# A change to a kernel

A Trainium2 kernel in raw Bass. Each change is traced through the code before it is run; then its result is given, and at the end why.

## The inputs

From the reference program:

~~~python
D_MODEL = 1024
BATCH = 1
SEQ = 256
DEPTH = 2
DEC_BATCH = 8
DEC_SEQ = 1
PAST_LEN = 2048
PAGE_SIZE = 128
N_EVEN = (DEPTH + 1) // 2
N_ODD = DEPTH // 2
ALPHA = (2 * DEPTH) ** 0.25
BETA = (8 * DEPTH) ** -0.25
LN_EPS = 1e-5
MIX_WIDTH = D_MODEL
A_HEADS = 4
A_DK = 128
A_DV = 128
A_WIDTH = A_HEADS * A_DV
A_CHUNK = 64
B_WIDTH = MIX_WIDTH - A_WIDTH
POOL_SIZES = (2, 4, 8, 16)
B_GROUPS = len(POOL_SIZES)
B_GW = B_WIDTH // B_GROUPS
POOL_CTX = max(POOL_SIZES) - 1
IN_A_WIDTH = 2 * A_HEADS * A_DK + 2 * A_WIDTH + B_WIDTH
C_HEADS = 16
C_KV_HEADS = 2
C_GROUP = C_HEADS // C_KV_HEADS
C_HD = 64
WINDOW = 128
C_SCALE = C_HD ** -0.5
IN_C_WIDTH = (C_HEADS + 2 * C_KV_HEADS) * C_HD
N_MEM = 256
M_HEADS = 4
M_HD = D_MODEL // M_HEADS
M_SCALE = M_HD ** -0.5
PEER_HEADS = 8
N_KEYS = 128
N_EXPERTS = N_KEYS * N_KEYS
PEER_DQ = 256
PEER_TOPK = 16
PEER_BLOCK = 128
kernel_name = 'hybrid_hgrn2_pool_swa_peer_step'
F32 = jnp.float32
~~~

The reference program's inputs, by name, type and shape:

~~~text
x_prompt: float32 [1, 256, 1024]
x_sample: float32 [8, 1, 1024]
mem_prompt: float32 [1, 256, 1024]
state_hgrn: float32 [1, 8, 4, 128, 128]
state_pool: float32 [1, 8, 15, 512]
cache_swa_k: float32 [1, 8, 128, 2, 64]
cache_swa_v: float32 [1, 8, 128, 2, 64]
cache_mem_k: float32 [2, 8, 256, 4, 256]
cache_mem_v: float32 [2, 8, 256, 4, 256]
w_in_a: float32 [1, 1024, 2560]
hgrn_gamma: float32 [2, 512]
hgrn_norm_g: float32 [1, 512]
pool_w: float32 [1, 4, 128, 128]
pool_scale: float32 [1, 512]
w_out_a: float32 [1, 1024, 1024]
w_in_c: float32 [1, 1024, 1280]
attn_sinks: float32 [1, 16]
w_out_c: float32 [1, 1024, 1024]
mem_wq: float32 [2, 1024, 1024]
mem_wkv: float32 [2, 1024, 2048]
mem_wo: float32 [2, 1024, 1024]
peer_wq: float32 [2, 1024, 2048]
peer_subkeys: float32 [2, 8, 2, 128, 128]
peer_u: float32 [2, 16384, 1024]
peer_v: float32 [2, 16384, 1024]
ln_g: float32 [2, 3, 1024]
ln_b: float32 [2, 3, 1024]
~~~

## The kernel

This version passes the check below. Parts that the changes do not touch are left out, as marked.

~~~python
from contextlib import ExitStack
import concourse.bass as bass
from concourse import mybir
F32 = mybir.dt.float32
F32R = mybir.dt.float32r
U32 = mybir.dt.uint32
ALU = mybir.AluOpType
ACT = mybir.ActivationFunctionType
AX = mybir.AxisListType.X
P = 128
D = 1024
DC = D // P
TP = 256
# ... lines 14 to 20 left out
BLK = 16
# ... lines 22 to 32 left out
NKEYS = 128
LOWEST = -3.0e38
SLOTS = 4
HC = DC // 2
KEYS_LATER = 3
C_ID, C_ONE, C_MEAN, C_HEAD, C_IOTA = (n * P for n in range(5))
# ... lines 39 to 44 left out
        step = Step(nc, io, top)
# ... lines 46 to 60 left out
class Step:
    def __init__(self, nc, io, top):
        self.nc, self.io = nc, io
        self.sb = lambda name, shape, dt=F32, ctx=top: ctx.enter_context(nc.sbuf_tensor(name, shape, dt))
        self.ring, self.ring_lo = self.pair("slab_ring", [P, SLOTS, D], "slab_ring_lo", [P, SLOTS, DC, P])
# ... lines 66 to 80 left out
        self.u_split = nc.alloc_semaphore("u_half_slab_split")
# ... lines 82 to 104 left out
    def pair(self, name, shape, name_r, shape_r, ctx=None):
# ... lines 106 to 113 left out
    ones = property(lambda s: s.const[:, C_ONE:C_ONE + P])
# ... lines 115 to 153 left out
    def slab(self, n):
        return self.ring[:, n % SLOTS, :].rearrange("p (c m) -> p c m", c=DC)
# ... lines 156 to 171 left out
    def load_constants(self):
        nc, io = self.nc, self.io
        x_ready = [self.sem(f"x_half_loaded{g}") for g in range(2)]
        with nc.Block("constants", no_gpsimd_drain=True) as block:
# ... lines 176 to 190 left out
            def _(act):
                for g, cs in enumerate(halves):
                    act.wait_ge(x_ready[g], 16)
                    nc.scalar.activation(xh[:, cs], self.x[:, cs], ACT.Copy).then_inc(x_split, 1)
# ... lines 195 to 213 left out
def split_high(step, act, n):
    nc, k = step.nc, step.split_number[n]
    step.wait_slab(act, n)
    for g in range(2):
# ... lines 218 to 223 left out
        nc.scalar.activation(step.slab_hi[:, (k + 1) % 2, cs], step.slab(n)[:, cs], ACT.Copy).then_inc(step.slab_hi_ready, 1)
def split_low(step, engine, n, halves):
    nc, k = step.nc, step.split_number[n]
    for g in halves:
        cs = slice(g * HC, (g + 1) * HC)
        engine.wait_ge(step.slab_hi_ready, 2 * k + g + 1)
        (nc.gpsimd if engine is nc.gpsimd else nc.vector).tensor_tensor(
            step.ring_lo[:, n % SLOTS, cs], step.slab(n)[:, cs], step.slab_hi[:, (k + 1) % 2, cs].bitcast(F32),
            ALU.subtract).then_inc(step.slab_lo_ready[g], 1)
def slabs_split(step, pool, n, halves=(0,)):
    for g in halves:
        pool.wait_ge(step.slab_lo_ready[g], step.split_number[n] + 1)
def product(step, pe, n, bank, s_part=None, operand=None, width=T, between=None):
# ... lines 237 to 240 left out
    for c in range(DC):
        if c % HC == 0:
            pe.wait_ge(step.slab_lo_ready[c // HC], k + 1)
# ... lines 244 to 247 left out
        last = nc.tensor.matmul(out, wl[:, c, :], xh[:, c, :], start=False, stop=(c == DC - 1))
# ... lines 249 to 255 left out
class Fold:
    def __init__(self, step, layer, which, count, room):
        self.step, self.layer, self.which, self.count = step, layer, which, count
# ... lines 259 to 282 left out
        self.read = step.sem(f"query_chunk_read_{tag}")
        self.corrected = step.sem(f"query_chunk_corrected_{tag}")
    bank = staticmethod(lambda k: (k + 3) % QUERY_BANKS)
# ... lines 286 to 290 left out
        step, nc = self.step, self.step.nc
# ... lines 292 to 313 left out
    def scalar(self, act, result, scale, after):
        step, nc = self.step, self.step.nc
        hi = step.operand[0]
        split_high(step, act, self.base)
        for c in range(DC):
            nc.scalar.activation(hi[:, c, :], step.mixed[:, c, :], ACT.Copy).then_inc(self.mixed_hi, 1)
        nc.scalar.activation(step.later[:, 0, :, T:TX], step.ln[:, self.sub].rearrange("p w c -> p c w"),
                             ACT.Copy).then_inc(self.mixed_hi, 1)
# ... lines 322 to 330 left out
        def columns(k):
            act.wait_ge(step.product_done, step.product_count(self.query + k))
            nc.scalar.activation(self.columns[:, k, :], step.ps[:, self.bank(k), T:TX], ACT.Copy,
# ... lines 334 to 364 left out
    def vector(self, dve, result, scale, after):
        step, nc = self.step, self.step.nc
        hi, lo = step.operand
        for c in range(DC):
            dve.wait_ge(self.mixed_hi, c + 1)
            nc.vector.tensor_tensor(lo[:, c, :], step.mixed[:, c, :], hi[:, c, :].bitcast(F32),
                                    ALU.subtract).then_inc(self.mixed_lo, 1)
            if c == HC - 1:
                split_low(step, dve, self.base, (1,))
        dve.wait_ge(self.mixed_hi, DC + 1)
        nc.vector.tensor_tensor(step.later[:, 1, :, T:TX], step.ln[:, self.sub].rearrange("p w c -> p c w"),
                                step.later[:, 0, :, T:TX].bitcast(F32), ALU.subtract)
        split_low(step, dve, self.base + 1, (1,))
        scaled = lambda j: (dve.wait_ge(self.scaled_hi, j + 1),
                            nc.vector.scalar_tensor_tensor(out=step.later[:, 1, j, 0:T], in0=step.x[:, j, :], scalar=self.g(j),
                                                           in1=step.later[:, 0, j, 0:T].bitcast(F32), op0=ALU.mult,
                                                           op1=ALU.subtract).then_inc(self.scaled_lo, 1))
# ... lines 382 to 393 left out
        for j in range(DC):
            nc.vector.tensor_tensor(step.x[:, j, :], step.x[:, j, :], mean, ALU.subtract).then_inc(self.centred, 1)
# ... lines 396 to 425 left out
        step, nc = self.step, self.step.nc
# ... lines 427 to 465 left out
def out_and_peer_query(step, layer, big, qT, keys, keys_ready):
    nc, io = step.nc, step.io
    NQ = 2 * PH
    L = f"_{layer}"
    flat = big[:].rearrange("p n t -> p (n t)")
    fold = Fold(step, layer, 1, NQ, flat)
    step.rstd = flat[:, 16 * T:17 * T]
    xh, xl = step.operand
    result = lambda k: qT[:, k, :]
    with nc.Block(f"out_cross_{layer}", no_gpsimd_drain=True) as block:
# ... lines 476 to 488 left out
        def _(act):
            def normed(n):
                j = n - 1
                if 0 <= j < DC:
# ... lines 493 to 496 left out
                    nc.scalar.activation(xh[:, j, :], step.x[:, j, :], ACT.Copy).then_inc(s_xh, 1)
            fold.scalar(act, result, 1.0, normed)
        @block.vector
        def _(dve):
            def scaled_and_low(n):
# ... lines 502 to 504 left out
                if 0 <= j < DC:
                    dve.wait_ge(s_xh, j + 1)
                    nc.vector.tensor_tensor(xl[:, j, :], step.x[:, j, :], xh[:, j, :].bitcast(F32), ALU.subtract)
# ... lines 508 to 512 left out
def memory_product(step, pe, n, k, mem, bank, s_read, early=2):
# ... lines 514 to 517 left out
    w = step.slab(n)
# ... lines 519 to 528 left out
def memory_copy(step, act, n, k, bank, s_read):
    nc = step.nc
    act.wait_ge(step.product_done, step.product_count(n))
    if k < DC:
        nc.scalar.activation(step.mem_k[:, k, :], step.ps[:, bank, 0:NMEM], ACT.Copy).then_inc(s_read, 1)
    else:
        out = step.mem_v[:, :, (k - DC) * P:(k - DC + 1) * P]
        nc.scalar.activation(out, step.ps[:, bank, 0:NMEM].rearrange("p (m f) -> p m f", m=NMEM // P),
                             ACT.Copy).then_inc(s_read, 1)
class MemoryProducts:
    def __init__(self, step, layer, base, mem, bank):
        self.step, self.base, self.mem, self.bank_of = step, base, mem, bank
        self.values_T = None
        self.read = step.sem(f"memory_chunk_copied{layer}")
# ... lines 543 to 559 left out
    def copy(self, act, k):
        step, nc = self.step, self.step.nc
        act.wait_ge(step.product_done, step.product_count(self.base + k))
        if k < DC:
            nc.scalar.activation(step.mem_k[:, k, :], self.bank(k)[:, 0:NMEM], ACT.Copy).then_inc(self.read, 1)
        else:
            nc.scalar.activation(self.values_T[:, k % 2, :], self.bank(k)[:, 0:NMEM], ACT.Copy).then_inc(self.copied, 1)
    def copy_transposed(self, act, k):
        if k < DC:
            return
        step, nc = self.step, self.step.nc
        act.wait_ge(self.turned, k - DC + 1)
        out = step.mem_v[:, :, (k - DC) * P:(k - DC + 1) * P]
        nc.scalar.activation(out, self.bank(k)[:, NMEM:2 * NMEM].rearrange("p (m f) -> p m f", m=NMEM // P),
                             ACT.Copy).then_inc(self.read, 1)
def hgrn_pool_mixer(step, layer):
# ... lines 576 to 579 left out
    with ExitStack() as ctx:
        def sb(name, shape, c=ctx, dt=F32):
            return step.sb(name, shape, dt, ctx=c)
# ... lines 583 to 604 left out
        with ExitStack() as c1, nc.Block("mixer_in", no_gpsimd_drain=True) as block:
# ... lines 606 to 637 left out
            def _(act):
# ... lines 639 to 642 left out
                for j, what in enumerate(order):
# ... lines 644 to 651 left out
                    elif what == "i":
                        nc.scalar.activation(vi[:, h * TP:(h + 1) * TP], bank[:, 0:TP], ACT.Copy)
                        nc.scalar.activation(vi[:, NP + h * TS:NP + (h + 1) * TS], bank[:, TP:T],
                                             ACT.Copy).then_inc(s_cp, 1)
                    else:
                        nc.scalar.activation(u_ext[:, h, CTX:CTX + TP], bank[:, 0:TP], ACT.Copy)
                        nc.scalar.activation(s_ext[:, h, :, CTX], bank[:, TP:T], ACT.Copy).then_inc(s_cp, 1)
            @block.vector
            def _(dve):
# ... lines 661 to 663 left out
                link(nc.vector.tensor_tensor(lbt[:, 1:3, :], gam[:], lbt[:, 0:1, :].to_broadcast([P, 2, H4]),
                                             ALU.subtract))
# ... lines 666 to 671 left out
                for j, what in enumerate(order):
                    if j + 2 < 20:
                        split_low(step, dve, base + j + 2, (1,))
                    if j >= N_SIG:
                        continue
                    dve.wait_ge(s_sig, j + 2)
                    h, sj = j % 4, sig[:, j % 2, :]
                    for lo, hi, a, b in ((0, TP, h * TP, (h + 1) * TP), (TP, T, NP + h * TS, NP + (h + 1) * TS)):
                        if what == "f":
                            last = nc.vector.tensor_scalar(fg[:, a:b], sj[:, lo:hi], oml[:, h:h + 1], lb[:, h:h + 1],
                                                           ALU.mult, ALU.add)
                        else:
                            dst = qs if what == "q" else sg
                            last = nc.vector.tensor_tensor(dst[:, a:b], sj[:, lo:hi], ps[:, j % 4, lo:hi], ALU.mult)
# ... lines 686 to 688 left out
        with ExitStack() as ctx2:
# ... lines 690 to 706 left out
            with ExitStack() as c1, nc.Block("mixer_lags", no_gpsimd_drain=True) as block:
# ... lines 708 to 727 left out
                HALF = NP // BLK // 2
# ... lines 729 to 733 left out
                def _(pe):
                    def spread(k):
# ... lines 736 to 740 left out
                        nc.tensor.matmul(ps[:, 6, :], step.ones,
# ... lines 742 to 755 left out
                    for j in range(BLK):
# ... lines 757 to 759 left out
                        for half in range(2):
                            w = HALF * LAG[j]
                            last = nc.tensor.matmul(ps[:, 2 * (j % 2) + half, 0:w], step.ones,
# ... lines 763 to 784 left out
                def _(pool):
# ... lines 786 to 790 left out
                    def decay_state(quarter):
                        cs = slice(quarter * NS // 4, (quarter + 1) * NS // 4)
# ... lines 793 to 797 left out
                    for part in range(2):
                        cs = slice(part * NS // 2, (part + 1) * NS // 2)
# ... lines 800 to 822 left out
                def _(dve):
# ... lines 824 to 827 left out
                    for h in range(H4):
                        cols = slice(h * TP, (h + 1) * TP)
# ... lines 830 to 835 left out
                    nc.vector.tensor_tensor(blocks(kd[:]), ends, cb, ALU.subtract).then_inc(s_kd, 1)
# ... lines 837 to 841 left out
                    def difference(j):
                        if j >= 3:
                            dve.wait_ge(s_pr, j - 1)
                        nc.vector.tensor_tensor(packed(dif, j), cb[:, :, j:], cb[:, :, :LAG[j]],
                                                ALU.subtract).then_inc(s_dif, 1)
# ... lines 847 to 891 left out
            with ExitStack() as c1, nc.Block("mixer_chain", no_gpsimd_drain=True) as block:
# ... lines 893 to 920 left out
                def _(pe):
                    def transposes(tile):
# ... lines 923 to 925 left out
                        for which, src in enumerate((kd, vi)):
                            for h in range(H4):
                                cols = slice(h * TP + tile * P, h * TP + (tile + 1) * P)
# ... lines 929 to 969 left out
                def _(act):
                    def evict(g):
                        first = P if g == 0 else 0
# ... lines 973 to 975 left out
                        nc.scalar.activation(inter[:, g % 2, first:], ps[:, 2 + g % 2, first:], ACT.Copy).then_inc(s_ev, 1)
                    for n in range(NBLK):
# ... lines 978 to 980 left out
                        nc.scalar.activation(tok_k[:, n % 2, :], ps[:, 5, :], ACT.Copy,
# ... lines 982 to 985 left out
                    nc.scalar.activation(rows_s[:], ps[:, 7, 0:P], ACT.Copy).then_inc(s_sr, 1)
                    evict(QUADS - 1)
                @block.vector
                def _(dve):
                    def add_inter(g):
                        first = 1 if g == 0 else 0
                        dve.wait_ge(s_iT, g + 1)
                        y = ps[:, 2 + g % 2, :].rearrange("p (n h t) -> p h n t", n=4, h=H4)[:, :, first:, 0:BLK]
                        o = out_h[:, 0:NP].rearrange("p (h n t) -> p h n t", h=H4, t=BLK)[:, :, 4 * g + first:4 * g + 4, :]
                        nc.vector.tensor_tensor(o, o, y, ALU.add).then_inc(s_ia, 1)
                    for n in range(NBLK):
# ... lines 997 to 999 left out
                        for h in range(H4):
# ... lines 1001 to 1003 left out
                            else:
# ... lines 1005 to 1007 left out
                                end = h * TP + (n + 1) * BLK - 1
                                ins = nc.vector.scalar_tensor_tensor(
                                    out=state[:, (n + 1) % 3, h, :], in0=state[:, n % 3, h, :],
                                    scalar=ecum[:, end:end + 1], in1=ps[:, n % 2, h * P:(h + 1) * P],
# ... lines 1012 to 1020 left out
        with ExitStack() as c1, nc.Block("mixer_gate", no_gpsimd_drain=True) as block:
# ... lines 1022 to 1037 left out
            def _(pool):
                src, first = u_ext, 0
                for lev in range(H4):
                    shift = 1 << lev
                    first += shift
# ... lines 1043 to 1045 left out
                    nc.gpsimd.tensor_tensor(dst[:, lev:, first:], src[:, lev:, first:],
                                            src[:, lev:, first - shift:CTX + TP - shift], ALU.add).then_inc(s_win, 1)
# ... lines 1048 to 1051 left out
                nc.gpsimd.tensor_tensor(pooled[:, :, 0:TP], pooled[:, :, 0:TP], u_ext[:, :, CTX:],
                                        ALU.subtract).then_inc(s_pool, 1)
# ... lines 1054 to 1065 left out
            def _(act):
# ... lines 1067 to 1071 left out
                for g in range(H4):
                    act.wait_ge(s_py, g + 1)
                    nc.scalar.activation(step.mixed[:, H4 + g, :], ps[:, 4 + g, 0:T], ACT.Copy, scale=psc[:, g:g + 1])
            @block.vector
            def _(dve):
# ... lines 1077 to 1081 left out
                nc.vector.tensor_tensor(pooled[:, :, TP:T], sums[:], s_ext[:, :, :, CTX],
                                        ALU.subtract).then_inc(s_pool, 1)
# ... lines 1084 to 1086 left out
                for h in range(H4):
                    for lo, hi, a, b in ((0, TP, h * TP, (h + 1) * TP), (TP, T, NP + h * TS, NP + (h + 1) * TS)):
                        nc.vector.scalar_tensor_tensor(out=step.mixed[:, h, lo:hi], in0=out_h[:, a:b],
                                                       scalar=ng[:, h:h + 1], in1=sg[:, a:b],
                                                       op0=ALU.mult, op1=ALU.mult)
def window_mixer(step, layer):
    nc, io, ps = step.nc, step.io, step.ps
    base = step.used
    with ExitStack() as ctx:
        def sb(name, shape, c=ctx, dt=F32):
            return step.sb(name, shape, dt, ctx=c)
# ... lines 1098 to 1104 left out
        mem, mem_lo = step.pair("memory_T1", [P, DC, NMEM], "memory_lo1", [P, DC, NMEM], ctx)
        mem_hi = sb("memory_hi1", [P, DC, NMEM], ctx, F32R)
# ... lines 1107 to 1115 left out
        with nc.Block("window_in", no_gpsimd_drain=True) as block:
# ... lines 1117 to 1130 left out
            def _(dve):
                for j in range(1, 14):
                    split_low(step, dve, base + j, (1,))
                    if j >= 10:
                        cs = slice(2 * (j - 10), 2 * (j - 9))
                        dve.wait_ge(s_mh, j - 9)
                        nc.vector.tensor_tensor(mem_lo[:, cs], mem[:, cs], mem_hi[:, cs].bitcast(F32), ALU.subtract)
# ... lines 1138 to 1144 left out
            def _(act):
                split_high(step, act, base + 1)
                for j in range(12):
                    split_high(step, act, base + j + 2)
                    if j >= 8:
                        cs = slice(2 * (j - 8), 2 * (j - 7))
                        act.wait_ge(late, 32)
                        nc.scalar.activation(mem_hi[:, cs], mem[:, cs], ACT.Copy).then_inc(s_mh, 1)
                    act.wait_ge(step.product_done, step.product_count(base + j))
                    if j < 8:
                        ins = nc.scalar.activation(step.q[:, j, :], ps[:, j % 4, 0:T], ACT.Copy, scale=HD ** -0.5)
                    elif j < 10:
                        ins = nc.scalar.activation(kT[:, j - 8, :], ps[:, j % 4, 0:T], ACT.Copy)
                    else:
                        ins = nc.scalar.activation(v_T[:, j - 10, :], ps[:, j % 4, 0:T], ACT.Copy)
# ... lines 1160 to 1162 left out
        with ExitStack() as c1, nc.Block("window_prompt", no_gpsimd_drain=True) as block:
# ... lines 1164 to 1184 left out
            def _(pool):
# ... lines 1186 to 1190 left out
                for e in range(2):
                    rows = slice(e * HD, (e + 1) * HD)
# ... lines 1193 to 1210 left out
            def _(pe):
                def scores(h):
                    e, j, kv = h % 2, h // 2, h // (HEADS_C // KV)
                    rows = slice(e * HD, (e + 1) * HD)
# ... lines 1215 to 1257 left out
            def _(dve):
# ... lines 1259 to 1261 left out
                def head_scores(h):
# ... lines 1263 to 1268 left out
                    for t, (lo, hi) in enumerate(QK):
                        last = nc.vector.tensor_reduce(neg[:, b, t:t + 1], sc[:, b, lo:hi], AX, ALU.max, negate=True)
                    link(last)
                    nc.vector.tensor_scalar(neg[:, b, :], neg[:, b, :], nsnk[:, h:h + 1], None, ALU.min).then_inc(s_m, 1)
                def head_rest(h):
# ... lines 1274 to 1277 left out
                    for t, (lo, hi) in enumerate(QK):
                        last = nc.vector.tensor_scalar(sc[:, b, lo:hi], sc[:, b, lo:hi], den[:, b, t:t + 1], None, ALU.mult)
                    last.then_inc(s_p, 1)
                def head_out(h):
                    e = h % 2
                    rows = slice(e * HD, (e + 1) * HD)
# ... lines 1284 to 1297 left out
            def _(act):
                def head_exp(h):
# ... lines 1300 to 1303 left out
                    for t, (lo, hi) in enumerate(QK):
                        nc.scalar.activation(sc[:, b, lo:hi], sc[:, b, lo:hi], ACT.Exp, bias=neg[:, b, t:t + 1],
                                             accum_out=den[:, b, t:t + 1])
                    nc.scalar.activation(esk[:, b, :], neg[:, b, :], ACT.Exp, bias=snk[:, h:h + 1]).then_inc(s_e, 1)
                def head_copy(h):
# ... lines 1309 to 1311 left out
                    nc.scalar.activation(pt[:, h % 2, :], ps[:, 2 + h % 2, 0:3 * P], ACT.Copy).then_inc(s_pt, 1)
                for h in range(HEADS_C):
                    head_exp(h)
                    if h == 0:
                        for kv in range(KV):
                            act.wait_ge(s_vT, kv + 1)
                            nc.scalar.activation(vt[:, :, kv, :], ps[:, 4 + kv, 0:TP].rearrange("p (a b) -> p a b", a=2),
                                                 ACT.Copy).then_inc(s_vc, 1)
                            nc.scalar.activation(vs[:, kv, :], ps[0:TS, 4 + kv, TP:TP + P], ACT.Copy).then_inc(s_vc, 1)
# ... lines 1321 to 1330 left out
        with ExitStack() as c1, nc.Block("window_sample", no_gpsimd_drain=True) as block:
# ... lines 1332 to 1374 left out
            def _(act):
# ... lines 1376 to 1381 left out
                nc.scalar.activation(own, ps[:, 2, 0:P].rearrange("p (a w r) -> p a w r", w=4, r=8), ACT.Copy).then_inc(s_pc, 1)
                act.wait_ge(s_o, 1)
                nc.scalar.activation(rows_o[:], ps[:, 3, 0:P], ACT.Copy).then_inc(s_or, 1)
            @block.vector
            def _(dve):
# ... lines 1387 to 1397 left out
                for e in range(2):
                    rows = slice(e * HD, (e + 1) * HD)
                    nc.vector.tensor_copy(dst[rows, :, :, TP:T], o[rows, :, e])
def cross_attention(step, layer):
    nc, io, ps = step.nc, step.io, step.ps
    base = step.used
    L = f"_{layer}"
    ck, cv = step.cache
    NR = P // MH
    with ExitStack() as ctx:
        own = step.own[:, 0:TS * MH * 2 * NR]
        own_row = bass.AP(step.own, 0, [step.own[:].ap[0], [MH * 2 * NR + 1, TS], [2 * NR, MH], [NR, 2]])
        with ExitStack() as c1, nc.Block("cross_attention" + L, no_gpsimd_drain=True) as block:
# ... lines 1411 to 1413 left out
            sm = step.sb("cross_small" + L, [P, 2, 2, 2], ctx=c1)
            ss = step.sb("cross_sample_p" + L, [P, NMEM], ctx=c1)
            ssm = step.sb("cross_sample_small" + L, [P, 2], ctx=c1)
# ... lines 1417 to 1534 left out
            def _(act):
# ... lines 1536 to 1543 left out
                def head_copy(h):
# ... lines 1545 to 1547 left out
                    nc.scalar.activation(pt[:, h % 2].rearrange("p a b -> p (a b)"), ps[:, 2 + h % 2, :],
                                         ACT.Copy).then_inc(s_pt, 1)
                act.wait_ge(s_zero, 1)
                nc.scalar.activation(own_row, step.q[:, :, TP:T].rearrange("p (h c) b -> p b h c", h=MH),
                                     ACT.Copy).then_inc(s_sq, 1)
# ... lines 1553 to 1563 left out
                nc.scalar.activation(own_row, ps[:, 7, 256:512].rearrange("p (c h r) -> p r h c", c=2, h=MH)[:, 0:TS],
                                     ACT.Copy).then_inc(s_sy, 1)
                head_copy(3)
                act.wait_ge(s_vs, 1)
                nc.scalar.activation(ss[:], ps[:, 6, 0:MHD], ACT.Copy).then_inc(s_so, 1)
# ... lines 1569 to 1609 left out
def peer(step, layer):
    nc, io, ps = step.nc, step.io, step.ps
    L = f"_{layer}"
    with ExitStack() as ctx:
        big = step.sb("expert_activations" + L, [P, NKEYS, T], ctx=ctx)
        rows = step.sb("decoded_expert_rows" + L, [P, 2, TOPK // 2], U32, ctx=ctx)
        gates = step.sb("decoded_gates" + L, [P, TOPK // 2], ctx=ctx)
        flat = big[:].rearrange("p n t -> p (n t)")
        end = NKEYS * T
        qT = flat[:, end - 2 * PH * T:].rearrange("p (k t) -> p k t", t=T)
        scratch = flat[:, end - 2 * PH * T - 8192:end - 2 * PH * T]
        keys_ready = step.sem("subkeys_ready" + L)
        out_and_peer_query(step, layer, big, qT, scratch[:, 0:2 * PH * P], keys_ready)
        peer_up(step, layer, big, qT, scratch, keys_ready, rows, gates)
        peer_down(step, layer, big, rows, gates)
PLAIN = 48
# ... lines 1626 to 1631 stand in the diff
def groups_after(n):
    return range(groups_before(n), groups_before(n + 1))
def peer_up(step, layer, big, qT, scratch, keys_ready, row_index, row_gate):
    nc, io, ps = step.nc, step.io, step.ps
    L = f"_{layer}"
    base = step.used
    ub = step.slabs[base][1]
    keys = scratch[:, 0:2 * PH * P].rearrange("p (k n) -> p k n", n=P)
# ... lines 1640 to 1649 left out
    NB = 3
    GBANKS = 6
    with ExitStack() as c1, nc.Block("peer_up" + L, no_gpsimd_drain=True) as block:
        hi = step.sb("u_hi" + L, [P, 4, HC, P], F32R, ctx=c1)
        pick = step.sb("selections" + L, [P, 3, 3, P], ctx=c1)
        pick_s = step.sb("decoded_selections" + L, [P, 3, TOPK], ctx=c1)
        row_f = step.sb("decoded_rows_float" + L, [P, 2, TOPK], ctx=c1)
        token_of = step.sb("decoded_token" + L, [P, TS], ctx=c1)[:]
        rows2 = step.sb("one_hot_rows" + L, [P, 2, GROUP, P], ctx=c1)
        cols2 = step.sb("one_hot_columns" + L, [P, 2, GROUP, P], ctx=c1)
        den = step.sb("gate_sums" + L, [P, 3, PH], ctx=c1)
        late = pick[:].rearrange("p a b n -> p (a b n)")
        rows = [rows2[:, 0], rows2[:, 1], late[:, 0:GROUP * P].rearrange("p (k n) -> p k n", k=GROUP)]
        cols = [cols2[:, 0], cols2[:, 1], late[:, GROUP * P:2 * GROUP * P].rearrange("p (k n) -> p k n", k=GROUP)]
        s_hi = step.sem("u_hi_ready" + L)
        s_g = step.sem("up_product_read" + L)
        s_sc = step.sem("routing_scores_ready" + L)
        s_sr = step.sem("routing_scores_read" + L)
        s_pad = step.sem("decoded_queries_placed" + L)
        s_rt = step.sem("routing_done" + L)
        s_e = step.sem("gate_exp_ready" + L)
        s_w = step.sem("gates_ready" + L)
# ... lines 1672 to 1682 left out
        def _(sp):
            with sp.Fori(1, NKEYS // SLOTS) as i:
                for s in range(SLOTS):
                    sp.wait_ge(step.u_product, half_done(SLOTS * i + s - SLOTS, 1))
                    sp.dma_start(step.ring[:, s, :], io["u"][layer * P + SLOTS * i + s]).then_inc(step.slab_ready[s], 16)
            step.loaded = base + NKEYS
            step.load_until(sp, base + NKEYS + SLOTS)
        def ready(i):
# ... lines 1691 to 1706 stand in the diff
            def scores(t):
                a, b = TILES[t]
                if t:
                    pe.wait_ge(s_sr, t)
                else:
                    pe.wait_ge(keys_ready, 16)
                for k in range(2 * PH):
                    last = nc.tensor.matmul(ps[0:b - a, 2 + k // 4, (k % 4) * P:(k % 4 + 1) * P], qT[:, k, a:b], keys[:, k, :],
                                            start=True, stop=True)
                last.then_inc(s_sc, 1)
            def decoded_scores():
                pe.wait_ge(s_sr, 2)
                pe.wait_ge(s_pad, 1)
                for q in range(2):
                    for m in range(4):
                        for group in range(4):
                            k = 2 * (4 * (group % 2) + m) + q
# ... lines 1724 to 1730 stand in the diff
                for g in range(2):
                    pe.wait_ge(step.u_split, 2 * (ub + SLOTS * i + s) + g + 1)
# ... lines 1733 to 1738 stand in the diff
                                                stop=(c == DC - 1))
                    last.then_inc(step.u_product, 1)
            def transposes(t):
                a, b = TILES[t]
                pe.wait_ge(s_w, t + 1)
                for w in range(3):
                    last = nc.tensor.transpose(ps[:, 2 + t, w * P:w * P + b - a], pick[0:b - a, t, w, :],
# ... lines 1746 to 1758 left out
            for s in range(SLOTS):
                up(0, s, True)
            for t, (first, end) in enumerate(((SLOTS, 8), (8, 28), (28, PLAIN))):
                if t == 1:
                    scores(1)
                elif t == 2:
                    decoded_scores()
                with pe.Fori(first // SLOTS, end // SLOTS) as i:
# ... lines 1767 to 1773 stand in the diff
                for g in groups_after(n):
# ... lines 1775 to 1787 stand in the diff
            def gelu_in_parts(n):
                gated = GROUP * groups_before(n)
                if gated == 0:
                    gelu(n // SLOTS, n % SLOTS)
                    return
                bank, kth = ps[:, n % 2, :], n - FIRST_GATED
                act.wait_ge(step.u_product, half_done(n, 1))
# ... lines 1795 to 1798 left out
            def store_gates(n, g):
                act.wait_ge(s_gp, g + 1)
                nc.scalar.activation(big[:, n + 1:NKEYS, g * GROUP:(g + 1) * GROUP],
                                     ps[:, 2 + g % GBANKS, :].rearrange("p (k n) -> p n k", k=GROUP)[:, n + 1:NKEYS, :],
                                     ACT.Copy).then_inc(s_gc, 1)
            def one_hot_columns(g):
# ... lines 1805 to 1811 left out
                nc.scalar.activation(cols[g % NB], cols[g % NB], ACT.Relu, scale=-1.0,
                                     bias=step.ones[:, 0:1]).then_inc(s_c, 1)
            nc.scalar.preload_act_table(ACT.Gelu_apprx_tanh)
            for s in range(2):
                for g in range(2):
                    high(0, s, g, first=True)
            with act.Fori(0, PLAIN // SLOTS) as i:
                for s in range(SLOTS):
                    ahead = (i, s + 2) if s < 2 else (i + 1, s - 2)
                    high(*ahead, 0)
                    gelu(i, s)
                    high(*ahead, 1)
            act.wait_ge(s_rt, 3)
            for w in (pick[:, 0, 2, :], pick[:, 1, 2, :], pick_s[:, 2, :]):
                nc.scalar.activation(w, w, ACT.Exp).then_inc(s_e, 1)
# ... lines 1827 to 1836 stand in the diff
                for g in groups_after(n):
                    store_gates(n, g)
                    if g % 2 == 0 and g + NB < GROUPS:
                        one_hot_columns(g + NB)
        @block.vector
        def _(dve):
            link = lambda ins, wait=True: step.link(dve, "vector", ins, wait)
            rest = take(2 * PH * P).rearrange("p (k n) -> p k n", n=P)
# ... lines 1845 to 1853 left out
            def route(t, heads, score, chosen):
                NQ, H = 2 * heads, slice(0, heads)
# ... lines 1856 to 1890 left out
                nc.vector.tensor_tensor(chosen(2).rearrange("p (h n) -> p h n", h=heads), best[:, H],
                                        best[:, H, 0:1].to_broadcast([P, heads, TOPK]), ALU.subtract)
# ... lines 1893 to 1923 left out
            link(nc.vector.scalar_tensor_tensor(out=row_f[:, 0, :], in0=pick_s[:, 1, :], scalar=float(NKEYS), in1=pick_s[:, 0, :],
                                                op0=ALU.mult, op1=ALU.add))
            link(nc.vector.scalar_tensor_tensor(out=row_f[:, 1, :], in0=pick_s[:, 0, :], scalar=float(NKEYS), in1=pick_s[:, 1, :],
                                                op0=ALU.mult, op1=ALU.add))
            link(nc.vector.tensor_scalar(row_f[:, 1, :], row_f[:, 1, :], float(TS), token, ALU.mult, ALU.add))
            if layer:
                link(nc.vector.tensor_scalar(row_f[:, 0, :], row_f[:, 0, :], float(layer * NKEYS * NKEYS), None, ALU.add))
            dve.wait_ge(s_w, 3)
            for r in range(2):
                lanes, some = slice(64 * r, 64 * r + 64), slice(8 * r, 8 * r + 8)
                nc.vector.tensor_copy(row_index[lanes], row_f[lanes, :, some])
                nc.vector.tensor_copy(row_gate[lanes, :], pick_s[lanes, 2, some])
# ... lines 1936 to 1940 left out
            def one_hots(g):
# ... lines 1942 to 1948 left out
                for k in range(GROUP):
                    token = slice(g * GROUP + k, g * GROUP + k + 1)
# ... lines 1951 to 1960 left out
            for n in range(PLAIN, NKEYS):
# ... lines 1962 to 1970 left out
    step.used += NKEYS
FIRST_GATED = next(n for n in range(NKEYS) if groups_before(n))
OWN_AT, VALUES_AT, SUM_FROM, UNROLLED = 10, (12, 18), 22, 32
def peer_down(step, layer, big, row_index, row_gate):
    nc, io, ps = step.nc, step.io, step.ps
    L = f"_{layer}"
    base = step.used
    vb = step.slabs[base][1]
    HALF = D // 2
# ... lines 1980 to 1982 left out
    dense = room[:, 0:NKEYS * TS]
# ... lines 1984 to 1993 left out
    with ExitStack() as c1, nc.Block("peer_down" + L, no_gpsimd_drain=True) as block:
        hi, lo = (part[:].rearrange("p c t -> p (c t)")[:, 0:4 * HALF].rearrange("p (b f) -> p b f", b=4)
                  for part in step.operand)
        wh = step.sb("w_hi" + L, [P, 2, TP], F32R, ctx=c1)
        wl = step.sb("w_lo" + L, [P, 2, TP], F32R, ctx=c1)
        got = step.sb("gathered_rows" + L, [P, NB, D], ctx=c1)
        s_hi = step.sem("v_hi_ready" + L)
# ... lines 2001 to 2023 left out
        def _(sp):
            sp.wait_ge(s_dense, 1)
            sp.dma_start(step.hidden, dense).then_inc(s_out, 16)
            with sp.Fori(1, NKEYS // SLOTS) as i:
# ... lines 2028 to 2030 left out
            step.loaded = base + NKEYS
            step.load_until(sp, base + NKEYS + SLOTS)
# ... lines 2033 to 2051 left out
        def _(act):
            def high(i, s, first):
                n = SLOTS * i + s
                act.wait_ge(step.slab_ready[s], 16 * (base // SLOTS + 1) + 16 * i)
                for g in range(2):
                    if not (first and s < 2):
                        act.wait_ge(s_y, 2 * n + g - 3)
                    if g:
                        nc.scalar.activation(wh[:, s % 2, :], big[:, n, 0:TP], ACT.Copy).then_inc(s_wh, 1)
                    nc.scalar.activation(hi[:, (2 * s + g) % 4, :], step.ring[:, s, g * HALF:(g + 1) * HALF],
                                         ACT.Copy).then_inc(s_hi, 1)
            nc.scalar.activation(dense.rearrange("p (n t) -> p n t", t=TS), big[:, :, TP:T], ACT.Copy).then_inc(s_dense, 1)
            for n in range(UNROLLED):
                high(n // SLOTS, n % SLOTS, n < SLOTS)
                if n == SUM_FROM:
                    act.wait_ge(s_val, NG // NB)
                    for g in range(2):
                        nc.scalar.activation(got[:, 0, g * HALF:(g + 1) * HALF], ps[:, 6 + g, :], ACT.Copy).then_inc(s_part, 1)
                for r in range(6):
                    if n == TOKENS_AT[r] + 1:
# ... lines 2072 to 2074 left out
                        nc.scalar.activation(z[t][:, g * HALF:(g + 1) * HALF], ps[0:b - a, 5, :], ACT.Copy).then_inc(s_xc, 1)
# ... lines 2076 to 2079 left out
            with act.Fori(UNROLLED // SLOTS, NKEYS // SLOTS) as i:
                for s in range(SLOTS):
                    high(i, s, False)
        @block.vector
        def _(dve):
            def low(i, s):
                n = SLOTS * i + s
                for g in range(2):
                    if g:
                        dve.wait_ge(s_wh, n + 1)
                        nc.vector.tensor_tensor(wl[:, s % 2, :], big[:, n, 0:TP], wh[:, s % 2, :].bitcast(F32),
                                                ALU.subtract).then_inc(s_wl, 1)
                    dve.wait_ge(s_hi, 2 * n + g + 1)
                    buf = (2 * s + g) % 4
                    nc.vector.tensor_tensor(lo[:, buf, :], step.ring[:, s, g * HALF:(g + 1) * HALF],
                                            hi[:, buf, :].bitcast(F32), ALU.subtract).then_inc(step.v_split, 1)
            for n in range(UNROLLED):
# ... lines 2097 to 2121 left out
                if n == UNROLLED - 1:
                    dve.wait_ge(s_std, 1)
                    link(nc.vector.reciprocal(std, std))
                    link(nc.vector.tensor_scalar(z[2], z[2], mv[:, 0:1], std, ALU.subtract, ALU.mult))
            with dve.Fori(UNROLLED // SLOTS, NKEYS // SLOTS) as i:
# ... lines 2127 to 2129 left out
        def _(pe):
            def down(i, s, first, final):
# ... lines 2132 to 2134 left out
                for g in range(2):
                    pe.wait_ge(step.v_split, 2 * (vb + n) + g + 1)
                    buf = (2 * s + g) % 4
                    for t in range(2):
                        bank, ts = ps[:, 2 * t + g, :], slice(t * P, (t + 1) * P)
                        nc.tensor.matmul(bank, wh[:, b, ts], hi[:, buf, :], start=first, stop=False)
                        nc.tensor.matmul(bank, wl[:, b, ts], hi[:, buf, :], start=False, stop=False)
                        last = nc.tensor.matmul(bank, wh[:, b, ts], lo[:, buf, :], start=False, stop=final)
# ... lines 2143 to 2158 left out
            def token_transposes(r):
# ... lines 2160 to 2162 left out
                for k in range(HC):
                    last = nc.tensor.transpose(ps[0:b - a, 5, k * P:(k + 1) * P], step.x[:, g * HC + k, a:b], step.ident)
# ... lines 2165 to 2173 left out
            with pe.Fori(UNROLLED // SLOTS, NKEYS // SLOTS - 1) as i:
                for s in range(SLOTS):
                    down(i, s, False, False)
            for s in range(SLOTS):
                down(NKEYS // SLOTS - 1, s, False, s == SLOTS - 1)
    step.used += NKEYS
    token_norm(step, layer, z, small, step.used if layer + 1 < LAYERS else None)
TOKEN_TILES = ((0, P), (P, TP), (TP, T))
def token_norm(step, layer, z, small, next_slab):
    nc, io, ps = step.nc, step.io, step.ps
    L = f"_{layer}"
    sub = layer * 3 + 2
    HALF = D // 2
    halves = [slice(g * HALF, (g + 1) * HALF) for g in range(2)]
    xh, xl = step.operand
    bank = lambda j: ps[:, (4 + j) % 8, 0:T]
# ... lines 2190 to 2193 left out
    with nc.Block("peer_norm" + L, no_gpsimd_drain=True) as block:
# ... lines 2195 to 2212 left out
        def _(dve):
# ... lines 2214 to 2224 left out
            def normed(t):
# ... lines 2226 to 2228 left out
                for g in range(2):
                    nc.vector.tensor_scalar(z[t][:, halves[g]], z[t][:, halves[g]], mv[:, 0:1], std, ALU.subtract,
# ... lines 2231 to 2239 left out
            def low(c):
                dve.wait_ge(s_ha, c + 1)
                nc.vector.tensor_tensor(xl[:, 2 * c + 1, :], step.x[:, 2 * c + 1, :], xh[:, 2 * c + 1, :].bitcast(F32), ALU.subtract)
# ... lines 2243 to 2254 left out
        def _(pe):
            for j in range(HC):
                nc.tensor.transpose(bank(j)[:, TP:T], z[2][:, j * P:(j + 1) * P], step.ident[0:TS, 0:TS])
            pe.wait_ge(s_z, 4)
            for j in range(HC, DC):
                nc.tensor.transpose(bank(j)[:, TP:T], z[2][:, j * P:(j + 1) * P], step.ident[0:TS, 0:TS])
            for t in range(2):
                for j in range(DC):
                    if j % HC == 0:
                        pe.wait_ge(s_zn, 2 * t + j // HC + 1)
# ... lines 2265 to 2268 left out
        def _(act):
# ... lines 2270 to 2276 left out
            for c in range(DC // 2):
# ... lines 2278 to 2280 left out
                if next_slab is not None:
                    act.wait_ge(s_xv, c + 1)
                    nc.scalar.activation(xh[:, j + 1, :], step.x[:, j + 1, :], ACT.Copy).then_inc(s_ha, 1)
        @block.gpsimd
        def _(pool):
# ... lines 2286 to 2288 left out
            for c in range(DC // 2):
                pool.wait_ge(s_hv, c + 1)
                nc.gpsimd.tensor_tensor(xl[:, 2 * c, :], step.x[:, 2 * c, :], xh[:, 2 * c, :].bitcast(F32),
                                        ALU.subtract).then_inc(s_xl, 1)
# ... lines 2293 to 2302 left out
def _constants():
# ... lines 2304 to 2307 left out
    c[:, C_BLK:C_END] = np.kron(np.eye(P // BLK), np.ones((BLK, 1)))
# ... lines 2309 to 2317 left out
    scan = np.ones((P, TP), np.float32)
# ... lines 2319 to 2324 left out
def kernel(**inputs):
# ... lines 2326 to 2349 left out
    first = (part, [wc[:, :nq]] + dup)
    outs = (a["w_out_a"][0], a["w_out_c"][0])
    cols = []
    for layer in range(LAYERS):
        cols += [*first[layer], a["mem_wkv"][layer], outs[layer], a["mem_wq"][layer], a["mem_wo"][layer],
# ... lines 2355 to 2392 left out
~~~

## The check

Each version is built for the chip and then run in the instruction-level simulator with its race detector on. The run must end, and the outputs must be finite and agree with the reference within bounds. A version can fail by a data race, a semaphore race, a deadlock, NaN or inf, wrong values, a read of memory that it has not written, or a refusal by the build. The simulator fills memory that was never written with NaN and refuses most reads of bytes that still belong to an earlier tile.

## Change 1, to the kernel above

~~~diff
--- before.py
+++ after.py
@@ -1626,6 +1626,7 @@
 GROUP = 4
 GROUPS = TP // GROUP
 FIRST_GROUPS = PLAIN + 4
+WHOLE = (SLOTS - 1, 1)
 LAST_GROUPS = NKEYS - 6
 def groups_before(n):
     return min(GROUPS, max(0, (n - FIRST_GROUPS) * GROUPS // (LAST_GROUPS - FIRST_GROUPS)))
@@ -1691,16 +1692,18 @@
             return 16 * (base // SLOTS + 1) + 16 * i
         @block.gpsimd
         def _(pool):
-            def split(i, s):
+            def split(i, s, plain):
                 for g in range(2):
                     pool.wait_ge(s_hi, 2 * (SLOTS * i + s) + g + 1)
                     buf = (2 * s + g) % 4
-                    nc.gpsimd.tensor_tensor(step.ring_lo[:, s, g * HC:(g + 1) * HC, :],
-                                            step.slab(s)[:, g * HC:(g + 1) * HC, :], hi[:, buf].bitcast(F32),
+                    some = slice(0, 1) if plain and (s, g) == WHOLE else slice(0, P)
+                    nc.gpsimd.tensor_tensor(step.ring_lo[:, s, g * HC:(g + 1) * HC, some],
+                                            step.slab(s)[:, g * HC:(g + 1) * HC, some], hi[:, buf, :, some].bitcast(F32),
                                             ALU.subtract).then_inc(step.u_split, 1)
-            with pool.Fori(0, NKEYS // SLOTS) as i:
-                for s in range(SLOTS):
-                    split(i, s)
+            for plain, (first, end) in ((True, (0, PLAIN)), (False, (PLAIN, NKEYS))):
+                with pool.Fori(first // SLOTS, end // SLOTS) as i:
+                    for s in range(SLOTS):
+                        split(i, s, plain)
             pool.wait_ge(step.u_split, 2 * (ub + NKEYS))
         @block.tensor
         def _(pe):
@@ -1724,7 +1727,7 @@
                             last = nc.tensor.matmul(ps[32 * group:32 * group + 32, 2, q * P:(q + 1) * P], padded[:, k, :],
                                                     keys[:, k, :], start=(m == 0), stop=(m == 3))
                 last.then_inc(s_sc, 1)
-            def up(i, s, first):
+            def up(i, s, first, plain=True):
                 if not (first and s < 2):
                     pe.wait_ge(s_g, SLOTS * i + s - 1)
                 bank = ps[:, s % 2, 0:T]
@@ -1733,6 +1736,10 @@
                     buf = (2 * s + g) % 4
                     for k in range(HC):
                         c = g * HC + k
+                        if plain and (s, g) == WHOLE:
+                            last = nc.tensor.matmul(bank, step.slab(s)[:, c, :], step.x[:, c, :], start=(c == 0),
+                                                    stop=(c == DC - 1))
+                            continue
                         nc.tensor.matmul(bank, hi[:, buf, k, :], xh[:, c, :], start=(c == 0), stop=False)
                         nc.tensor.matmul(bank, hi[:, buf, k, :], xl[:, c, :], start=False, stop=False)
                         last = nc.tensor.matmul(bank, step.ring_lo[:, s, c, :], xh[:, c, :], start=False,
@@ -1767,7 +1774,7 @@
                     for s in range(SLOTS):
                         up(i, s, False)
             for n in range(PLAIN, NKEYS):
-                up(n // SLOTS, n % SLOTS, False)
+                up(n // SLOTS, n % SLOTS, False, False)
                 if n == PLAIN + 1:
                     for tile in range(2):
                         transposes(tile)
@@ -1775,13 +1782,15 @@
                     gates(g)
         @block.scalar
         def _(act):
-            def high(i, s, g, first=False):
+            def high(i, s, g, first=False, plain=True):
                 if g == 0:
                     act.wait_ge(step.slab_ready[s], ready(i))
                 if not first:
                     act.wait_ge(step.u_product, half_done(SLOTS * i + s - 2, g))
                 buf = (2 * s + g) % 4
-                nc.scalar.activation(hi[:, buf], step.slab(s)[:, g * HC:(g + 1) * HC, :], ACT.Copy).then_inc(s_hi, 1)
+                some = slice(0, 1) if plain and (s, g) == WHOLE else slice(0, P)
+                nc.scalar.activation(hi[:, buf, :, some], step.slab(s)[:, g * HC:(g + 1) * HC, some],
+                                     ACT.Copy).then_inc(s_hi, 1)
             def gelu(i, s):
                 act.wait_ge(step.u_product, half_done(SLOTS * i + s, 1))
                 nc.scalar.activation(big[:, SLOTS * i + s, :], ps[:, s % 2, 0:T], ACT.Gelu_apprx_tanh).then_inc(s_g, 1)
@@ -1827,10 +1836,10 @@
             nc.scalar.preload_act_table(ACT.Gelu_apprx_tanh)
             for n in range(PLAIN, NKEYS):
                 if n + 2 < NKEYS:
-                    high((n + 2) // SLOTS, (n + 2) % SLOTS, 0)
+                    high((n + 2) // SLOTS, (n + 2) % SLOTS, 0, plain=False)
                 gelu_in_parts(n)
                 if n + 2 < NKEYS:
-                    high((n + 2) // SLOTS, (n + 2) % SLOTS, 1)
+                    high((n + 2) // SLOTS, (n + 2) % SLOTS, 1, plain=False)
                 if n == FIRST_GROUPS - 1:
                     act.wait_ge(s_sel, 2)
                     one_hot_columns(1)
~~~

### Trace

1. Hunks, in order.
   - `WHOLE = (3, 1)`: a new constant naming ring slot 3, second half of the contraction.
   - Pool `split`: for plain slabs at `WHOLE` it subtracts only column 0 of each chunk. It touches `ring_lo`, `slab(s)`, `hi` and `u_split`. One loop becomes two, 0..12 and 12..32.
   - PE `up`: new `plain` flag. At `WHOLE` there is one fp32 matmul per chunk from `step.slab(s)` and `step.x` into bank `s % 2`.
   - PE late calls pass `False`.
   - ACT `high`: column 0 only at `WHOLE`. It touches `hi` and `s_hi`.
   - ACT late calls pass `plain=False`.

2. Do the three engines agree on which slabs are plain? The affected slabs have s = 3: n = 3, 7, ..., 47.
   - Pool runs i = 0..11 plain (n 0..47), then i = 12..31.
   - PE uses the default `plain=True` in `up(0, s, True)` and in the Fori ranges (4,8), (8,28), (28,48), and False from n = 48.
   - ACT's plain loop issues `ahead`. At i = 11 it issues slabs 46, 47, 48 and 49. Slabs 48 and 49 have s = 0 and 1, so the True default does not matter there. Slab 51 comes from n = 49 with `plain=False`.
   - All three switch between slab 47 and slab 51.

3. Semaphore counts. Each half still gives one `s_hi` and one `u_split`.
   - Slab 3, half 1: Pool waits for `s_hi` ≥ 2·3+1+1 = 8, and PE waits for `u_split` ≥ 2·(ub+3)+2.
   - Slab 47 waits for 96 on `s_hi`. The second loop starts at slab 48 with 97, and the last slab, 127, reaches 256.
   - `last` is bound on the `continue` path before `last.then_inc(step.u_product, 1)`, so that count also holds. No wait becomes unreachable.

4. Does PE read the slab before its DMA lands? PE's wait on `u_split` follows Pool's subtract. That subtract waited on `s_hi`, and ACT raised it after `act.wait_ge(step.slab_ready[s], ready(i))` at g = 0. The chain reaches the full 16. The refill of slot s waits on `half_done(SLOTS * i + s - SLOTS, 1)`, which the last fp32 matmul of that slab meets. The read is ordered at both ends.

5. Are unwritten columns of `hi` read? For (3, 1) `buf` = 7 % 4 = 3, shared with (1, 1). On the first trip slab 1 fills all of buffer 3, then slab 3 writes column 0 of each chunk. PE no longer reads `hi` for that half, and Pool reads only column 0, just written. Slab 5 rewrites the whole buffer before PE uses it. ACT's overwrite waits for the half of slab n − 2. This closes.

6. Accumulation group. For `WHOLE`, c runs 4..7, so `start=(c == 0)` is false and `stop` is true at c = 7. The group was opened at c = 0 by the hi matmul in half 0. Output is 264 fp32 columns, 1056 bytes of one 2048-byte bank. The Trainium skill's PSUM page says a matmul without the first flag adds where the bit is set, and half 0 set those columns. An fp32 moving operand 264 wide is within 512. Both fp32 operands are in SBUF, which is legal.

7. Is `step.x` the right operand? In `out_and_peer_query`, `xh` is a copy of `step.x` and `xl = step.x - xh`, so `xh + xl` equals `x`. `peer_down` later transposes `step.x` for the residual, so it survives this block. The printed lines of `peer_up` show no writer of it.

8. Are the bytes of `step.slab(s)` still the weights when PE reads them? Earlier, PE never read the slab in this block, only `hi` and `ring_lo`. The new read is of `ring` after Pool has written `ring_lo`. These come from `self.pair("slab_ring", [P, SLOTS, D], "slab_ring_lo", [P, SLOTS, DC, P])`, two equal-sized names in one call. The body of `pair`, lines 106 to 113, is left out. What do the printed lines say about sharing?
   - Ordinary separate tensors use `sb`. `memory_hi1` is made that way with F32R, while `memory_T1` and `memory_lo1` come from `pair`. A helper of several lines for two plain allocations would have no purpose.
   - Each of these two pairs is used as an in-place subtraction: `mem_lo = mem - mem_hi` at the same indices, and `ring_lo[:, n % SLOTS] = slab(n) - slab_hi`.
   - The u refill waits for the product, not merely for the split. That fits low parts living in the slot, though it would also be a conservative wait with separate buffers.
   - Space is tight. `big` alone is 128·264·4 = 135168 bytes and the ring is 16384 of roughly 208 KiB. A second 16384 for the low parts is hard to fit.

   The evidence favours one address under an F32 name and an F32R name.

9. Consequence under that sharing, for slab 3, half 1. Pool writes `ring_lo[:, 3, 4:8, 0:1] = slab - hi`, which replaces column 0 of chunks 4..7 by the rounding remainder. Then PE waits for exactly that `u_split` and multiplies `slab(3)[:, c, :]`. Columns 1..127 are intact. Column 0, the output row m = 0, contributes almost nothing from c = 4..7. The `hi` column 0 that holds the missing part is no longer multiplied. Half of one expert's dot product is lost in slabs 3, 7, ..., 47: twelve experts of 16384 in each layer.

10. Would that show? Each token picks 8·16 = 128 experts, so about 264·128·12/16384 ≈ 25 token-expert pairs per layer meet a broken activation. Each has its pre-GELU sum altered by an ordinary-sized amount, finite and far above the precision that the three-product split is built to keep. The bound of the check is not printed, so the margin is not certain. The race detector has nothing to report, since the write is ordered before the read.

11. If the two names were separate, step 8 would leave true weights in the slab and the fp32 product would be at least as accurate as the split one. That is the remaining route to a pass.

12. Weighing: counts, order, buffer reuse and legality all close. The riskiest new access is the read of `step.slab(s)` after `ring_lo` was written for column 0. On the likelier layout that read sees a remainder where a weight belonged, on every schedule. The forecast is finite but wrong values, with the unprinted body of `pair` and the unprinted bound as the doubt.

Verdict before the run: it gives wrong values (chance of passing: 36 in 100).

### Result

The version read memory that it had not written, or went out of bounds.

~~~text
RuntimeError: Attempt to read data for sbuf tensor slab_ring (id: 6) accessed memory that's potentially conflicting with
  - slab_ring_lo_49 (line 108, 
~~~

## Trying a fix

Steps 8 and 9 found this: the message's `slab_ring` (id 6) is the fp32 read, and `slab_ring_lo_49` at line 108, inside `pair`, where the text is cut, the overlay. The token subtract must write outside the slab yet keep its `u_split` count; column 0 of `hi` serves.

~~~diff
--- before.py
+++ after.py
@@ -1698,5 +1698,8 @@
                     buf = (2 * s + g) % 4
                     some = slice(0, 1) if plain and (s, g) == WHOLE else slice(0, P)
-                    nc.gpsimd.tensor_tensor(step.ring_lo[:, s, g * HC:(g + 1) * HC, some],
+                    low = step.ring_lo[:, s, g * HC:(g + 1) * HC, some]
+                    if plain and (s, g) == WHOLE:
+                        low = hi[:, buf, :, some]
+                    nc.gpsimd.tensor_tensor(low,
                                             step.slab(s)[:, g * HC:(g + 1) * HC, some], hi[:, buf, :, some].bitcast(F32),
                                             ALU.subtract).then_inc(step.u_split, 1)
~~~

The half read by the fp32 matmul keeps its loaded weights, and all counts stay. The new write to buffer 3 of `hi` follows ACT's `s_hi`; ACT's rewrite for slab n + 2 follows PE's product, which waited for `u_split`. No space is added. In-place output to an F32R buffer, and the mixed accumulation group, remain risks, as do any left-out lines that touch `step.x`; they weigh little. Chance of passing: 85 in 100.

The patched version passed the check.

The pass confirms that the fp32 read of the slab is accepted once the token subtract lands in column 0 of `hi`, and that the mixed accumulation group stays within the bounds; the patched version was not run on a chip. It cures the fault, since the slot keeps its loaded weights through PE's product. The change is kept whole, with every count. The in-place write into `hi` was tested only with the rest.

## Why change 1 failed

The rule comes from the check: most reads of bytes that still belong to an earlier tile are refused, here a read of bytes last written under the other name of the pair. Before the change PE read the slab's weights only through `hi` and `ring_lo` in this block, and ACT's and Pool's reads of a half of the slab were not preceded by a write of its low part since that slab was loaded.

The body of `pair` is left out. If its two names start at one address, as the in-place subtractions suggest, the code without this refusal multiplies remainders in column 0 where weights belong, losing most of chunks 4 to 7 for output row 0 in slabs 3, 7, ..., 47. Wrong sums follow; whether they exceed the bound was not run.

The trace in hindsight. The cause was found in steps 8 and 9, but step 12 forecast "finite but wrong values". Step 10 tested only one detector: "The race detector has nothing to report, since the write is ordered before the read." It never asked about the other rule in the check, that the simulator "refuses most reads of bytes that still belong to an earlier tile". Step 8 had already favoured "one address under an F32 name and an F32R name"; the new read under the first name after a write under the second meets that rule directly, and the run stops before any output is compared.

Step 11's route to a pass through separate buffers is excluded by the message. Step 10's 25 pairs recounts correctly (264·128·12/16384 = 24.75) but was never reached. Steps 2, 3 and 6 stand, and the patched version's pass agrees with them.

To carry over. When a change adds a read through one of two names that share bytes, check which name wrote those bytes last, down to a single column; this simulator refuses most reads of bytes last written under the other name before any value is compared.
